# Gated linear attention layer with squared-ReLU MLP and RMS norms

A Trainium2 kernel in Tile, and a series of changes to it. Each change is traced through the code, then its result is given.

The kernel loads `xT` and the weights, splits most fp32 operands into a high and a low F32R part, and builds most products from three accumulating matmuls in PSUM. For each of 4 heads it forms the decay in `gate`, scales queries and keys around a chunk midpoint, and carries the state over eight 128-token chunks, while `pairs` mixes in projections of this and neighbouring heads. The output projection, the second norm, the feed-forward blocks and the final norm follow. `run(False)` is the fast path; a flag computed from the decay range decides whether `run(True)` recomputes everything inside `tc.If`. Tile pools with per-tag slot counts and tracked dependencies order all engines, and a manual edge on each `x1[t]` load holds it behind the last head's gating product into the first half of `og[7]`.

## The reference

~~~python
import jax, jax.numpy as jnp
from jax import lax
import numpy as np
D_MODEL = 1024
BATCH = 1
SEQ = 1024
DEPTH = 1
N_MIXERS = 2
D_FF = 4 * D_MODEL
EPS = 1e-6
GLA_HEADS = 4
GLA_DK = D_MODEL // 2
GLA_DV = D_MODEL
GLA_HEAD_K = GLA_DK // GLA_HEADS
GLA_HEAD_V = GLA_DV // GLA_HEADS
GLA_GATE_RANK = 16
GLA_GATE_NORM = 16.0
GLA_CHUNK = 64
GLA_IN = 2 * GLA_DK + 2 * GLA_DV + GLA_GATE_RANK
FOX_HEADS = 16
FOX_HEAD_DIM = D_MODEL // FOX_HEADS
FOX_BLOCK = 128
FOX_IN = 3 * D_MODEL + FOX_HEADS + D_MODEL
kernel_name = "gla_fox_interleaved_hybrid"
def rms_norm(x, g):
    xf = x.astype(jnp.float32)
    y = xf * lax.rsqrt(jnp.mean(xf * xf, axis=-1, keepdims=True) + EPS)
    return (y * g.astype(jnp.float32)).astype(x.dtype)
def sqrelu_mlp(h, w1, w2):
    return jnp.square(jax.nn.relu(h @ w1)) @ w2
def gla_mixer(h, w_in, w_gk_up, b_gk, g_onorm, w_out):
    B, S, _ = h.shape
    C = GLA_CHUNK
    N = S // C
    proj = h @ w_in
    q, k, v, r, gk_low = jnp.split(
        proj, [GLA_DK, 2 * GLA_DK, 2 * GLA_DK + GLA_DV, 2 * GLA_DK + 2 * GLA_DV], axis=-1)
    log_a = jax.nn.log_sigmoid((gk_low @ w_gk_up + b_gk).astype(jnp.float32)) / GLA_GATE_NORM
    def to_chunks(t, dh):
        return t.astype(jnp.float32).reshape(B, N, C, GLA_HEADS, dh).transpose(1, 0, 3, 2, 4)
    qc = to_chunks(q, GLA_HEAD_K) * (GLA_HEAD_K ** -0.5)
    kc = to_chunks(k, GLA_HEAD_K)
    vc = to_chunks(v, GLA_HEAD_V)
    gc = to_chunks(log_a, GLA_HEAD_K)
    causal = jnp.tril(jnp.ones((C, C), dtype=bool))
    def step(state, inp):
        qb, kb, vb, gb = inp
        b = jnp.cumsum(gb, axis=-2)
        o_inter = jnp.einsum('bhck,bhkv->bhcv', qb * jnp.exp(b), state)
        diff = b[:, :, :, None, :] - b[:, :, None, :, :]
        decay = jnp.exp(jnp.where(causal[:, :, None], diff, -jnp.inf))
        attn = jnp.einsum('bhik,bhjk,bhijk->bhij', qb, kb, decay)
        o_intra = jnp.einsum('bhij,bhjv->bhiv', attn, vb)
        b_last = b[:, :, -1:, :]
        k_dec = kb * jnp.exp(b_last - b)
        state = state * jnp.exp(b_last[:, :, 0, :])[..., None] + jnp.einsum('bhck,bhcv->bhkv', k_dec, vb)
        return state, o_inter + o_intra
    state0 = jnp.zeros((B, GLA_HEADS, GLA_HEAD_K, GLA_HEAD_V), jnp.float32)
    _, o = lax.scan(step, state0, (qc, kc, vc, gc))
    o = o.transpose(1, 0, 3, 2, 4).reshape(B, S, GLA_HEADS, GLA_HEAD_V).astype(h.dtype)
    o = rms_norm(o, g_onorm).reshape(B, S, GLA_DV)
    return (o * jax.nn.silu(r)) @ w_out
def fox_mixer(h, w_in, b_f, g_q, g_k, w_out):
    B, S, _ = h.shape
    H, Dh = FOX_HEADS, FOX_HEAD_DIM
    nb = S // FOX_BLOCK
    proj = h @ w_in
    q, k, v, f_logit, o_gate = jnp.split(
        proj, [D_MODEL, 2 * D_MODEL, 3 * D_MODEL, 3 * D_MODEL + H], axis=-1)
    q = rms_norm(q.reshape(B, S, H, Dh), g_q).transpose(0, 2, 1, 3)
    k = rms_norm(k.reshape(B, S, H, Dh), g_k).transpose(0, 2, 1, 3)
    v = v.reshape(B, S, H, Dh).transpose(0, 2, 1, 3)
    log_f = jax.nn.log_sigmoid((f_logit + b_f).astype(jnp.float32))
    c = jnp.cumsum(log_f, axis=1).transpose(0, 2, 1)
    scale = Dh ** -0.5
    key_pos = jnp.arange(S)
    q_blocks = q.reshape(B, H, nb, FOX_BLOCK, Dh).transpose(2, 0, 1, 3, 4)
    c_blocks = c.reshape(B, H, nb, FOX_BLOCK).transpose(2, 0, 1, 3)
    def attend(args):
        qb, cq, blk = args
        s = jnp.einsum('bhqd,bhkd->bhqk', qb, k).astype(jnp.float32) * scale
        s = s + cq[..., None] - c[:, :, None, :]
        q_pos = blk * FOX_BLOCK + jnp.arange(FOX_BLOCK)
        s = jnp.where(key_pos[None, :] <= q_pos[:, None], s, -jnp.inf)
        p = jax.nn.softmax(s, axis=-1)
        return jnp.einsum('bhqk,bhkd->bhqd', p.astype(v.dtype), v)
    o = lax.map(attend, (q_blocks, c_blocks, jnp.arange(nb)))
    o = o.transpose(1, 0, 3, 2, 4).reshape(B, S, D_MODEL)
    return (o * jax.nn.sigmoid(o_gate)) @ w_out
def setup_inputs(seed: int = 0) -> dict:
    key = jax.random.key(seed)
    ks = jax.random.split(key, 24)
    f32 = jnp.float32
    nrm = lambda k, shape, fan_in: jax.random.normal(k, shape, f32) * (fan_in ** -0.5)
    gain = lambda k, n: 1.0 + 0.05 * jax.random.normal(k, (n,), f32)
    return {
        "x": jax.random.normal(ks[0], (BATCH, SEQ, D_MODEL), f32),
        "l0_norm_mix": gain(ks[1], D_MODEL),
        "l0_w_in": nrm(ks[2], (D_MODEL, GLA_IN), D_MODEL),
        "l0_w_gk_up": nrm(ks[3], (GLA_GATE_RANK, GLA_DK), GLA_GATE_RANK),
        "l0_b_gk": 0.1 * jax.random.normal(ks[4], (GLA_DK,), f32),
        "l0_g_onorm": gain(ks[5], GLA_HEAD_V),
        "l0_w_out": nrm(ks[6], (GLA_DV, D_MODEL), GLA_DV),
        "l0_norm_ffn": gain(ks[7], D_MODEL),
        "l0_w_ff1": nrm(ks[8], (D_MODEL, D_FF), D_MODEL),
        "l0_w_ff2": nrm(ks[9], (D_FF, D_MODEL), D_FF),
        "l1_norm_mix": gain(ks[10], D_MODEL),
        "l1_w_in": nrm(ks[11], (D_MODEL, FOX_IN), D_MODEL),
        "l1_b_f": jax.random.uniform(ks[12], (FOX_HEADS,), f32, 1.0, 5.0),
        "l1_g_q": gain(ks[13], FOX_HEAD_DIM),
        "l1_g_k": gain(ks[14], FOX_HEAD_DIM),
        "l1_w_out": nrm(ks[15], (D_MODEL, D_MODEL), D_MODEL),
        "l1_norm_ffn": gain(ks[16], D_MODEL),
        "l1_w_ff1": nrm(ks[17], (D_MODEL, D_FF), D_MODEL),
        "l1_w_ff2": nrm(ks[18], (D_FF, D_MODEL), D_FF),
        "final_norm": gain(ks[19], D_MODEL),
    }
def reference(x, l0_norm_mix, l0_w_in, l0_w_gk_up, l0_b_gk, l0_g_onorm, l0_w_out,
              l0_norm_ffn, l0_w_ff1, l0_w_ff2,
              l1_norm_mix, l1_w_in, l1_b_f, l1_g_q, l1_g_k, l1_w_out,
              l1_norm_ffn, l1_w_ff1, l1_w_ff2, final_norm):
    layers = (
        (l0_norm_mix, (l0_w_in, l0_w_gk_up, l0_b_gk, l0_g_onorm, l0_w_out), l0_norm_ffn, l0_w_ff1, l0_w_ff2),
        (l1_norm_mix, (l1_w_in, l1_b_f, l1_g_q, l1_g_k, l1_w_out), l1_norm_ffn, l1_w_ff1, l1_w_ff2),
    )
    mixers = (gla_mixer, fox_mixer)
    for i in range(DEPTH):
        norm_mix, mix_params, norm_ffn, w1, w2 = layers[i]
        x = x + mixers[i % N_MIXERS](rms_norm(x, norm_mix), *mix_params)
        x = x + sqrelu_mlp(rms_norm(x, norm_ffn), w1, w2)
    return rms_norm(x, final_norm)
_drawn_inputs = setup_inputs
def setup_inputs(seed=0):
    import zlib
    import numpy as np
    out = dict(_drawn_inputs(seed))
    spreads = {}
    factors = {}
    for name, (base, spread) in spreads.items():
        noise = np.random.default_rng([zlib.crc32(name.encode()), seed]).standard_normal(out[name].shape)
        drawn = base * np.exp(spread * noise) if base else spread * noise
        out[name] = __import__('jax').numpy.asarray(drawn.astype(out[name].dtype))
    for name, factor in factors.items():
        out[name] = (out[name] * factor).astype(out[name].dtype)
    return out
~~~

## The kernel

This version passes the check below.

~~~python
from contextlib import ExitStack
import concourse.bass as bass
import concourse.tile as tile
from concourse import mybir
from concourse._compat import with_exitstack
from concourse.masks import make_identity
F32 = mybir.dt.float32
F32R = mybir.dt.float32r
BF16 = mybir.dt.bfloat16
U16 = mybir.dt.uint16
I32 = mybir.dt.int32
AF = mybir.ActivationFunctionType
ALU = mybir.AluOpType
P = 128
T = 1024
D = 1024
KT = D // P
TT = T // P
H = 4
DV = 256
FF = 4096
NF = FF // P
EPS = 1e-6
GN = 1.0 / 16.0
QS = 128.0 ** -0.5
MID = 63
LEVELS = (64, 32, 16, 8, 4, 2, 1)
RANGE = 960.0
def order_after(tc, inst, other):
    tc.add_manual_dep(
        inst.ins, other.ins.name,
        mybir.DependencyInfo(mybir.DependencyClass.Sync, mybir.DependencyReason.DATA),
        reason="memory of the earlier phase",
    )
def pairs(a, b, span=None):
    n, m = span or len(a), len(b)
    i = j = 0
    while i < len(a) or j < m:
        if j * n <= i * m and j < m or i == len(a):
            b[j]()
            j += 1
        else:
            a[i]()
            i += 1
@with_exitstack
def hybrid_trunk(ctx: ExitStack, tc: tile.TileContext, x, xT, w_head, w_r, w_gk, w_up,
                 w_out, w_ff1, w_ff2, vecs, g_fin, out):
    nc = tc.nc
    act, dve, pe, pool = nc.scalar, nc.vector, nc.tensor, nc.gpsimd
    sb = ctx.enter_context(tc.tile_pool(name="sb", bufs=1))
    ps = ctx.enter_context(tc.tile_pool(name="ps", bufs=1, space=bass.MemoryType.PSUM))
    act.preload_act_table_set("natural_log_exp_and_others")
    BUFS = dict(big=4, raw=2, w8=3, v8=2, qk=5, og=8, L=2, t4=3, at=1, t2=1, c4=2,
                S=1, Shl=1, on=2, wup=1, st=8, mm=4, gl=4)
    SHAPE = dict(big=[P, 8, 512], raw=[P, 1024], w8=[P, 2, 1024], v8=[P, 2, 1024], qk=[P, 1024],
                 og=[P, 1024], L=[P, 2, 512], t4=[P, 2, 512], at=[P, 512], t2=[P, 2, 512],
                 c4=[P, 1024], S=[P, DV], Shl=[P, 2, DV], on=[P, DV], wup=[P, 512], st=[P, 8],
                 mm=[P, 512], gl=[P, 512])
    count = [0]
    def new(tag, dtype=F32):
        count[0] += 1
        pool_ = ps if tag in ("mm", "gl") else sb
        return pool_.tile(SHAPE[tag], dtype, tag=tag, bufs=BUFS[tag], name=f"{tag}{count[0]}")
    def f32(ap):
        return ap.bitcast(F32)
    def flat(ap):
        return ap.rearrange("p a b -> p (a b)")
    def mm(o, w, m, start, stop):
        pe.matmul(o, w, m, start=start, stop=stop)
    def mm3(o, whi, wlo, mhi, mlo, start, stop):
        mm(o, whi, mhi, start, False)
        mm(o, whi, mlo, False, False)
        mm(o, wlo, mhi, False, stop)
    def split(hi, lo, src):
        act.activation(hi, src, AF.Copy)
        dve.tensor_tensor(lo, src, f32(hi), op=ALU.subtract)
    vec = sb.tile([P, 30], F32, name="vec")
    nc.scalar.dma_start(vec[:, 0:22], vecs)
    g_mix, b_gk, g_on, g_ffn = vec[:, 0:8], vec[:, 8:12], vec[:, 12:14], vec[:, 14:22]
    one, eps, nb_gk = vec[:, 22:23], vec[:, 23:24], vec[:, 24:28]
    pool.memset(one, 1.0)
    pool.memset(eps, EPS)
    pool.tensor_scalar(nb_gk, b_gk, -1.0, None, op0=ALU.mult)
    ident = sb.tile([P, P], F32, name="ident")
    make_identity(nc, ident)
    ones = sb.tile([P, P], F32, name="ones")
    pool.memset(ones, 1.0)
    cmask = sb.tile([P, 1, P], F32, name="cmask")
    pool.memset(cmask, 1.0)
    pool.affine_select(cmask[:, 0, :], cmask[:, 0, :], [[1, P]], ALU.is_ge, 0.0, base=0, channel_multiplier=-1)
    top = sb.tile([P, 8 * H], F32, name="top")
    def rstd_of(y, ss, n, cnt):
        m, t = new("st")[:, 0:n], new("st")[:, 0:n]
        act.activation(y, ss, AF.Ln, scale=1.0 / cnt, bias=eps)
        act.activation(y, y, AF.Exp, scale=-0.5)
        dve.tensor_scalar(m, ss, -0.5 / cnt, -0.5 * EPS, op0=ALU.mult, op1=ALU.add)
        if n == 1:
            dve.scalar_tensor_tensor(t, y, y, m, op0=ALU.mult, op1=ALU.mult)
        else:
            dve.tensor_tensor(t, y, y, op=ALU.mult)
            dve.tensor_tensor(t, t, m, op=ALU.mult)
        dve.scalar_tensor_tensor(y, t, 1.5, y, op0=ALU.add, op1=ALU.mult)
    def bc(ap, shape):
        return ap.to_broadcast(shape)
    def unit(src, tag="w8", cuts=1):
        raw = new("raw")
        hl = new(tag, F32R)
        with tc.high_priority():
            n = 1024 // cuts
            for c in range(cuts):
                cs = slice(c * n, (c + 1) * n)
                nc.sync.dma_start(raw[:, cs], src[:, cs])
                split(hl[:, 0, cs], hl[:, 1, cs], raw[:, cs])
        return hl
    def run(general):
        stat = {n: sb.tile([P, w], F32, tag=n, bufs=1, name=f"{n}{int(general)}")
                for n, w in dict(ss1=8, rstd1=8, ss2=8, rstd2=8, ss3=16, rstd3=8).items()}
        ss1, rstd1, ss2, rstd2, ss3, rstd3 = (stat[n] for n in ("ss1", "rstd1", "ss2", "rstd2", "ss3", "rstd3"))
        xs = [[new("big", F32R) for hl in range(2)] for hf in range(2)]
        def X(hf, hl, kt):
            return xs[hf][hl][:, kt, :]
        def xtok(t, hl, kt):
            return xs[t // 4][hl][:, kt, (t % 4) * P:(t % 4) * P + P]
        def load_x(kt):
            raw = new("og")
            g = g_mix[:, kt:kt + 1]
            for hf in range(2):
                r = raw[:, hf * 512:(hf + 1) * 512]
                if kt == 0:
                    nc.sync.dma_start(r, xT[kt * P:(kt + 1) * P, hf * 512:(hf + 1) * 512])
                elif hf == 0:
                    nc.sync.dma_start(raw, xT[kt * P:(kt + 1) * P, :])
                dve.tensor_scalar(X(hf, 0, kt), r, g, None, op0=ALU.mult)
                dve.scalar_tensor_tensor(X(hf, 1, kt), r, g, f32(X(hf, 0, kt)), op0=ALU.mult, op1=ALU.subtract)
        pq = [new("mm") for _ in range(2)]
        pk = [new("mm") for _ in range(2)]
        pv = [new("gl") for _ in range(4)]
        u = None
        for kt in range(KT):
            load_x(kt)
            if kt % 2 == 0:
                u = unit(w_head[0, kt // 2], cuts=2 if kt == 0 else 1)
            w = [u[:, hl, (kt % 2) * 512:(kt % 2) * 512 + 512] for hl in range(2)]
            st, sp = kt == 0, kt == KT - 1
            for hf in range(2):
                for o, c0 in ((pq, 0), (pk, P)):
                    mm3(o[hf], w[0][:, c0:c0 + P], w[1][:, c0:c0 + P], X(hf, 0, kt), X(hf, 1, kt), st, sp)
                for t in range(4 * hf, 4 * hf + 4):
                    o = pv[t // 2][:, (t % 2) * DV:(t % 2) * DV + DV]
                    mm3(o, xtok(t, 0, kt), xtok(t, 1, kt), w[0][:, 256:512], w[1][:, 256:512],
                        st and t % 2 == 0, sp and t % 2 == 1)
        for t in range(TT):
            xr = new("og")
            nc.sync.dma_start(xr, x[t * P:(t + 1) * P, :])
            act.activation(xr, xr, AF.Square, accum_out=ss1[:, t:t + 1])
        rstd_of(rstd1, ss1, 8, D)
        rbc = new("c4")
        for hf in range(2):
            dg = new("t2")[:, 0, :]
            pb = new("gl")
            for c in range(4):
                cs = slice(c * P, c * P + P)
                dve.tensor_scalar(dg[:, cs], ident, rstd1[:, hf * 4 + c:hf * 4 + c + 1], None, op0=ALU.mult)
                mm(pb[:, cs], ones, dg[:, cs], True, True)
            act.activation(rbc[:, hf * 512:(hf + 1) * 512], pb, AF.Copy)
        def half(hf):
            return slice(hf * 512, hf * 512 + 512)
        def evac_q(dst, hf, p_, scale):
            if scale is None:
                dve.tensor_tensor(dst[:, half(hf)], p_, rbc[:, half(hf)], op=ALU.mult)
            else:
                dve.scalar_tensor_tensor(dst[:, half(hf)], p_, scale, rbc[:, half(hf)], op0=ALU.mult, op1=ALU.mult)
        def evac_v(v8, t, p_):
            c = t % 4
            dst = [v8[:, hl, c * DV:(c + 1) * DV] for hl in range(2)]
            act.activation(dst[0], p_, AF.Copy, scale=rstd1[:, t:t + 1])
            dve.scalar_tensor_tensor(dst[1], p_, rstd1[:, t:t + 1], f32(dst[0]), op0=ALU.mult, op1=ALU.subtract)
        q, k, A, v, og = {}, {}, {}, {}, {}
        q[0], k[0] = new("qk"), new("qk")
        for hf in range(2):
            evac_q(q[0], hf, pq[hf], QS)
            evac_q(k[0], hf, pk[hf], None)
        for hf in range(2):
            v[0, hf] = new("v8", F32R)
            for t in range(4 * hf, 4 * hf + 4):
                evac_v(v[0, hf], t, pv[t // 2][:, (t % 2) * DV:(t % 2) * DV + DV])
        wgr = new("og")
        nc.sync.dma_start(wgr[:, 0:128], w_gk)
        wgs = new("og", F32R)
        wgr3 = wgr[:, 0:128].rearrange("p (k r) -> p k r", r=16)
        wgs5 = wgs.rearrange("p (k g b r) -> p k g b r", k=8, g=4, b=2)
        for g in range(4):
            split(wgs5[:, :, g, 0, :], wgs5[:, :, g, 1, :], wgr3)
        wur = new("og")
        for g in range(8):
            nc.sync.dma_start(wur[g * 16:(g + 1) * 16, 0:512], w_up)
        wus = new("wup", F32R)
        act.activation(wus, wur[:, 0:512], AF.Copy)
        for r0 in (32, 96):
            rs = slice(r0, r0 + 32)
            dve.tensor_tensor(wus[rs, :], wur[rs, 0:512], f32(wus[rs, :]), op=ALU.subtract)
        gk = new("c4", F32R)
        for hf in range(2):
            pg = new("mm")
            for kt in range(KT):
                for hl in range(2):
                    mm(pg, wgs[:, kt * P:(kt + 1) * P], X(hf, hl, kt), kt == 0 and hl == 0, kt == KT - 1 and hl == 1)
            tg = new("t2")[:, 0, :]
            dve.tensor_tensor(tg, pg, rbc[:, half(hf)], op=ALU.mult)
            act.activation(gk[:, half(hf)], tg, AF.Copy)
            dve.tensor_tensor(gk[64:128, half(hf)], tg[64:128, :], f32(gk[64:128, half(hf)]), op=ALU.subtract)
        ops = {}
        state = {}
        def gate(h, hf):
            if hf == 0:
                A[h] = new("qk")
            zp = new("gl")
            mm(zp, wus[:, h * P:(h + 1) * P], gk[:, half(hf)], True, True)
            lr = new("t2")
            l, r = lr[:, 0, :], lr[:, 1, :]
            act.activation(l, zp, AF.Abs, bias=b_gk[:, h:h + 1])
            act.activation(l, l, AF.Exp, scale=-1.0)
            act.activation(l, l, AF.Ln, bias=one)
            act.activation(r, zp, AF.Relu, scale=-1.0, bias=nb_gk[:, h:h + 1])
            dve.tensor_tensor(r, r, l, op=ALU.add)
            ah = A[h][:, half(hf)]
            for c in range(4):
                cs = slice(c * P, c * P + P)
                dve.tensor_tensor_scan(ah[:, cs], ones, r[:, cs], 0.0, op0=ALU.mult, op1=ALU.add)
        def chunks(ap):
            return ap.rearrange("p (c t) -> p c t", t=P)
        def prep_fast(h, hf):
            a = chunks(A[h][:, half(hf)])
            L = new("L")
            lq, lk = L[:, 0, :], L[:, 1, :]
            dve.tensor_tensor(chunks(lq), a, bc(a[:, :, MID:MID + 1], [P, 4, P]), op=ALU.subtract)
            act.activation(lk, lq, AF.Exp, scale=GN)
            act.activation(lq, lq, AF.Exp, scale=-GN)
            e = state[h, hf] = new("st")
            e3 = e.rearrange("p (b c) -> p b c", b=2)
            act.activation(e3[:, 0, :].unsqueeze(2), a[:, :, MID:MID + 1], AF.Exp, scale=-GN)
            pool.tensor_copy(e3[:, 1, :].unsqueeze(2), chunks(lq)[:, :, P - 1:P])
            pool.tensor_copy(top[:, 8 * h + 4 * hf:8 * h + 4 * hf + 4].unsqueeze(2), a[:, :, P - 1:P])
            dve.tensor_tensor(lq, lq, q[h][:, half(hf)], op=ALU.mult)
            dve.tensor_tensor(lk, lk, k[h][:, half(hf)], op=ALU.mult)
            ops[h, hf] = lq, lk
        def scores_fast(h, hf):
            lq, lk = ops[h, hf]
            dp = new("gl")
            for c in range(4):
                cs = slice(c * P, c * P + P)
                mm(dp[:, cs], lk[:, cs], lq[:, cs], True, True)
            at = new("at")
            dve.tensor_tensor(chunks(at), chunks(dp), bc(cmask, [P, 4, P]), op=ALU.mult)
            finish_prep(h, hf, at, lq, lk)
        def finish_prep(h, hf, at, lq, lk):
            ah, qb, kd = (new("t4", F32R) for _ in range(3))
            split(ah[:, 0, :], ah[:, 1, :], at)
            split(qb[:, 0, :], qb[:, 1, :], lq)
            kp = new("gl")
            for c in range(4):
                cs = slice(c * P, c * P + P)
                pe.transpose(kp[:, cs], lk[:, cs], ident)
            split(kd[:, 0, :], kd[:, 1, :], kp)
            ops[h, hf] = ah, qb, kd
        def prep_general(h, hf):
            a = A[h][:, half(hf)]
            qh, kh = q[h][:, half(hf)], k[h][:, half(hf)]
            at = new("at")
            pool.memset(at, 0.0)
            dp = new("gl")
            for c in range(4):
                cs = slice(c * P, c * P + P)
                mm(dp[:, cs], kh[:, cs], qh[:, cs], True, True)
            dve.copy_predicated(chunks(at), bc(ident.bitcast(I32).unsqueeze(1), [P, 4, P]), chunks(dp))
            for s in LEVELS:
                nb = 64 // s
                L = new("L")
                lq, lk = L[:, 0, :], L[:, 1, :]
                a3 = a.rearrange("p (n t) -> p n t", t=2 * s)
                d3 = lq.rearrange("p (n t) -> p n t", t=2 * s)
                q3 = qh.rearrange("p (n t) -> p n t", t=2 * s)
                dve.tensor_tensor(d3, a3, bc(a3[:, :, s - 1:s], [P, 4 * nb, 2 * s]), op=ALU.subtract)
                act.activation(d3[:, :, s:], d3[:, :, s:], AF.Exp, scale=-GN)
                act.activation(d3[:, :, :s], d3[:, :, :s], AF.Exp, scale=GN)
                dve.tensor_tensor(lk, lq, kh, op=ALU.mult)
                dve.tensor_tensor(d3[:, :, s:], d3[:, :, s:], q3[:, :, s:], op=ALU.mult)
                lp = new("gl")
                for c in range(4):
                    mm(lp[:, c * 64:(c + 1) * 64], lk[:, c * P:(c + 1) * P], d3[:, c * nb:(c + 1) * nb, s:], True, True)
                a4 = at.rearrange("p (c n t) -> p c n t", c=4, t=2 * s)[:, :, :, s:]
                m4 = bc(level_mask[s].bitcast(U16).rearrange("p o (n t) -> p o n t", t=s), [P, 4, nb, s])
                dve.copy_predicated(a4, m4, lp[:, 0:256].rearrange("p (c n t) -> p c n t", c=4, t=s))
            L = new("L")
            lq, lk = L[:, 0, :], L[:, 1, :]
            act.activation(lq, a, AF.Exp, scale=-GN)
            e = state[h, hf] = new("st")
            e3 = e.rearrange("p (b c) -> p b c", b=2)
            pool.memset(e3[:, 0, :], 1.0)
            pool.tensor_copy(e3[:, 1, :].unsqueeze(2), chunks(lq)[:, :, P - 1:P])
            dve.tensor_tensor(lq, lq, qh, op=ALU.mult)
            dve.tensor_tensor(chunks(lk), chunks(a), bc(chunks(a)[:, :, P - 1:P], [P, 4, P]), op=ALU.subtract)
            act.activation(lk, lk, AF.Exp, scale=GN)
            dve.tensor_tensor(lk, lk, kh, op=ALU.mult)
            finish_prep(h, hf, at, lq, lk)
        def chunk(h, c):
            hf, cc = c // 4, c % 4
            (ah, qb, kd), v8 = ops[h, hf], v[h, hf]
            ks = slice(cc * P, cc * P + P)
            vs = slice(cc * DV, cc * DV + DV)
            o_, s_ = new("gl"), None
            o = o_[:, 0:DV]
            if c > 0:
                S = state[h, "S"]
                mm3(o, qb[:, 0, ks], qb[:, 1, ks], S[:, 0, :], S[:, 1, :], True, False)
            mm3(o, ah[:, 0, ks], ah[:, 1, ks], v8[:, 0, vs], v8[:, 1, vs], c == 0, True)
            if c < TT - 1:
                s_ = o_[:, DV:2 * DV]
                mm3(s_, kd[:, 0, ks], kd[:, 1, ks], v8[:, 0, vs], v8[:, 1, vs], True, True)
                e = state[h, hf].rearrange("p (b c) -> p b c", b=2)
                if general:
                    g_here, g_next = e[:, 1, cc:cc + 1], None
                else:
                    en = state[h, (c + 1) // 4].rearrange("p (b c) -> p b c", b=2)
                    g_here, g_next = state.get((h, "g")), new("st")[:, 0:1]
                    pool.tensor_tensor(g_next, e[:, 1, cc:cc + 1], en[:, 0, (c + 1) % 4:(c + 1) % 4 + 1], op=ALU.mult)
                    state[h, "g"] = g_next
                if c == 0:
                    state[h, "Z"] = new("S")
                    dve.tensor_copy(state[h, "Z"], s_)
                else:
                    dve.scalar_tensor_tensor(state[h, "Z"], state[h, "Z"], g_here, s_, op0=ALU.mult, op1=ALU.add)
                S = state[h, "S"] = new("Shl", F32R)
                Z = state[h, "Z"]
                if general:
                    split(S[:, 0, :], S[:, 1, :], Z)
                else:
                    act.activation(S[:, 0, :], Z, AF.Copy, scale=g_next)
                    dve.scalar_tensor_tensor(S[:, 1, :], Z, g_next, f32(S[:, 0, :]), op0=ALU.mult, op1=ALU.subtract)
            if c == 0:
                og[2 * h], og[2 * h + 1] = new("og"), new("og")
            ss = new("st")
            on = ops["on", c % 2] = new("on")
            act.activation(on, o, AF.Square, accum_out=ss[:, 0:1])
            rstd_of(ss[:, 1:2], ss[:, 0:1], 1, DV)
            act.activation(on, o, AF.Copy, scale=ss[:, 1:2])
        def chunk_out(h, c):
            on = ops["on", c % 2]
            tp = new("gl")
            for j in range(2):
                pe.transpose(tp[:, j * P:(j + 1) * P], on[:, j * P:(j + 1) * P], ident)
            for j in range(2):
                act.activation(og[2 * h + j][:, c * P:(c + 1) * P], tp[:, j * P:(j + 1) * P], AF.Copy,
                               scale=g_on[:, j:j + 1])
        def gla_steps(h):
            if general:
                return [[lambda: gate(h, 0)], [lambda: gate(h, 1)]] + [
                    f for hf in range(2) for f in
                    [[lambda hf=hf: prep_general(h, hf)]] +
                    [[lambda c=c: chunk(h, c), lambda c=c: chunk_out(h, c)] for c in range(4 * hf, 4 * hf + 4)]]
            return [[lambda: gate(h, 0), lambda: gate(h, 1)],
                    [lambda: prep_fast(h, 0)],
                    [lambda: scores_fast(h, 0), lambda: prep_fast(h, 1)],
                    [lambda: chunk(h, 0)],
                    [lambda: chunk(h, 1), lambda: chunk_out(h, 0)],
                    [lambda: chunk(h, 2), lambda: chunk_out(h, 1)],
                    [lambda: chunk(h, 3), lambda: chunk_out(h, 2)],
                    [lambda: scores_fast(h, 1), lambda: chunk_out(h, 3)],
                    [lambda: chunk(h, 4)],
                    [lambda: chunk(h, 5), lambda: chunk_out(h, 4)],
                    [lambda: chunk(h, 6), lambda: chunk_out(h, 5)],
                    [lambda: chunk(h, 7), lambda: chunk_out(h, 6)],
                    [lambda: chunk_out(h, 7)]]
        def proj(box, u, hf, part):
            if part == 0:
                box["p"] = new("mm")
            for kt in range(4 * part, 4 * part + 4):
                ws = slice(kt * P, (kt + 1) * P)
                mm3(box["p"], u[:, 0, ws], u[:, 1, ws], X(hf, 0, kt), X(hf, 1, kt), kt == 0, kt == KT - 1)
            return box["p"]
        def q_steps(h):
            box = {}
            def go(which, hf, part):
                if hf == 0 and part == 0:
                    box["u"] = unit(w_head[h, which])
                    (q, k)[which][h] = new("qk")
                p_ = proj(box, box["u"], hf, part)
                if part == 1:
                    evac_q((q, k)[which][h], hf, p_, (QS, None)[which])
            return [lambda w=w, hf=hf, part=part: go(w, hf, part)
                    for w in range(2) for hf in range(2) for part in range(2)]
        def v_steps(h):
            box = {}
            def go(t):
                if t == 0:
                    box["u"] = [unit(w_head[h, 2]), unit(w_head[h, 3])]
                if t % 4 == 0:
                    v[h, t // 4] = new("v8", F32R)
                p_ = new("mm")
                for kt in range(KT):
                    u = box["u"][kt // 4]
                    ws = slice((kt % 4) * DV, (kt % 4 + 1) * DV)
                    mm3(p_[:, 0:DV], xtok(t, 0, kt), xtok(t, 1, kt), u[:, 0, ws], u[:, 1, ws], kt == 0, kt == KT - 1)
                evac_v(v[h, t // 4], t, p_[:, 0:DV])
            return [lambda t=t: go(t) for t in range(TT)]
        def r_steps(h):
            box = {}
            def go(j, hf, part):
                if hf == 0 and part == 0:
                    box[j] = unit(w_r[2 * h + j])
                p_ = proj(box, box[j], hf, part)
                if part == 1:
                    re = new("t2")
                    rr, e = re[:, 0, :], re[:, 1, :]
                    dve.tensor_tensor(rr, p_, rbc[:, half(hf)], op=ALU.mult)
                    act.activation(e, rr, AF.Exp, scale=-1.0)
                    act.activation(e, e, AF.Ln, bias=one)
                    act.activation(e, e, AF.Exp, scale=-1.0)
                    dve.tensor_tensor(rr, rr, e, op=ALU.mult)
                    o = og[2 * h + j][:, half(hf)]
                    return dve.tensor_tensor(o, o, rr, op=ALU.mult)
            return [lambda j=j, hf=hf, part=part: go(j, hf, part)
                    for hf in range(2) for j in range(2) for part in range(2)]
        def all_of(fs):
            return lambda: [f() for f in fs]
        vs = {h: v_steps(h) for h in range(1, H)}
        fill = {0: q_steps(1) + vs[1][:4],
                1: vs[1][4:] + q_steps(2) + r_steps(0) + vs[2][:4],
                2: vs[2][4:] + q_steps(3) + r_steps(1) + vs[3][:4],
                3: vs[3][4:] + r_steps(2)}
        for h in range(H):
            pairs([all_of(fs) for fs in gla_steps(h)], fill[h])
        last = [f() for f in r_steps(3)][3]
        if not general:
            over = new("st")
            dve.tensor_reduce(over[:, 0:1], top, axis=mybir.AxisListType.X, op=ALU.max)
            dve.tensor_scalar(over[:, 1:2], over[:, 0:1], RANGE, None, op0=ALU.is_gt)
            pf = new("gl")
            mm(pf[:, 0:1], ones, over[:, 1:2], True, True)
            dve.tensor_copy(flag, pf[:, 0:1])
        ogs = [[new("big", F32R) for hl in range(2)] for hf in range(2)]
        for hf in range(2):
            for i in range(8):
                split(ogs[hf][0][:, i, :], ogs[hf][1][:, i, :], og[i][:, half(hf)])
        x1 = {}
        wtags = ["w8", "w8", "w8", "v8", "v8"]
        wn = [0]
        def unit2(src):
            wn[0] += 1
            return unit(src, wtags[(wn[0] - 1) % 5])
        def out_proj(hf, dh, units):
            for c in range(4):
                t = hf * 4 + c
                if t not in x1:
                    x1[t] = new("qk") if t < 5 else flat(new("L" if t < 7 else "t4"))
                    order_after(tc, nc.sync.dma_start(x1[t], x[t * P:(t + 1) * P, :]), last)
                p_ = new("mm")
                ks = slice(c * P, c * P + P)
                for kt in range(KT):
                    u = units[kt // 2]
                    ws = slice((kt % 2) * 512, (kt % 2) * 512 + 512)
                    mm3(p_, ogs[hf][0][:, kt, ks], ogs[hf][1][:, kt, ks], u[:, 0, ws], u[:, 1, ws],
                        kt == 0, kt == KT - 1)
                xd = x1[t][:, half(dh)]
                dve.tensor_tensor(xd, p_, xd, op=ALU.add)
        x1t = {}
        def X1(hf, hl, kt):
            if hf == 0:
                return x1t[0, hl, kt // 2][:, half(kt % 2)]
            return x1t[1, hl][:, kt, :]
        def norm2(hf):
            xn = []
            for c in range(4):
                t = hf * 4 + c
                xt = flat(new("t4")) if c < 2 else new("c4")
                act.activation(xt, x1[t], AF.Square, accum_out=ss2[:, t:t + 1])
                rstd_of(rstd2[:, t:t + 1], ss2[:, t:t + 1], 1, D)
                dve.tensor_scalar(xt, x1[t], rstd2[:, t:t + 1], None, op0=ALU.mult)
                xn.append(xt)
            for kt in range(KT):
                if hf == 0 and kt % 2 == 0:
                    x1t[0, 0, kt // 2], x1t[0, 1, kt // 2] = new("og", F32R), new("og", F32R)
                elif hf == 1 and kt == 0:
                    x1t[1, 0], x1t[1, 1] = new("big", F32R), new("big", F32R)
                p_ = new("gl")
                for c in range(4):
                    pe.transpose(p_[:, c * P:(c + 1) * P], xn[c][:, kt * P:(kt + 1) * P], ident)
                hi, lo = X1(hf, 0, kt), X1(hf, 1, kt)
                act.activation(hi, p_, AF.Copy, scale=g_ffn[:, kt:kt + 1])
                dve.scalar_tensor_tensor(lo, p_, g_ffn[:, kt:kt + 1], f32(hi), op0=ALU.mult, op1=ALU.subtract)
        wo0 = [unit2(w_out[i]) for i in range(4)]
        out_proj(0, 0, wo0)
        wo1 = [unit2(w_out[4 + i]) for i in range(4)]
        out_proj(0, 1, wo1)
        norm2(0)
        out_proj(1, 1, wo1)
        wo0 = [unit2(w_out[i]) for i in range(4)]
        out_proj(1, 0, wo0)
        norm2(1)
        gfin = None
        NB = NF // 2
        for b in range(NB):
            u1 = [unit2(w_ff1[2 * b + f]) for f in range(2)]
            a = new("big", F32R).rearrange("p (f l h) t -> p f l h t", f=2, l=2)
            for hf in range(2):
                rs = new("t2" if hf == 0 else "t4")
                for f in range(2):
                    p_ = new("mm")
                    for kt in range(KT):
                        ws = slice(kt * P, (kt + 1) * P)
                        mm3(p_, u1[f][:, 0, ws], u1[f][:, 1, ws], X1(hf, 0, kt), X1(hf, 1, kt), kt == 0, kt == KT - 1)
                    r = rs[:, f, :]
                    act.activation(r, p_, AF.Relu)
                    dve.tensor_tensor(r, r, r, op=ALU.mult)
                    split(a[:, f, 0, hf, :], a[:, f, 1, hf, :], r)
            u2 = [unit2(w_ff2[2 * b + f]) for f in range(2)]
            if b == NB - 1:
                gfin = new("c4")
                nc.sync.dma_start(gfin, g_fin)
            for t in range(TT):
                ks = slice((t % 4) * P, (t % 4) * P + P)
                y = new("og") if b == NB - 1 else None
                for dh in range(2):
                    p_ = new("mm")
                    for f in range(2):
                        mm3(p_, a[:, f, 0, t // 4, ks], a[:, f, 1, t // 4, ks],
                            u2[f][:, 0, half(dh)], u2[f][:, 1, half(dh)], f == 0, f == 1)
                    xd = x1[t][:, half(dh)]
                    dve.tensor_tensor(xd, p_, xd, op=ALU.add)
                    if b == NB - 1:
                        act.activation(y[:, half(dh)], xd, AF.Square, accum_out=ss3[:, 2 * t + dh:2 * t + dh + 1])
                if b == NB - 1:
                    ss = ss3[:, 2 * t:2 * t + 1]
                    dve.tensor_tensor(ss, ss, ss3[:, 2 * t + 1:2 * t + 2], op=ALU.add)
                    rstd_of(rstd3[:, t:t + 1], ss, 1, D)
                    for dh in range(2):
                        dve.scalar_tensor_tensor(y[:, half(dh)], x1[t][:, half(dh)], rstd3[:, t:t + 1],
                                                 gfin[:, half(dh)], op0=ALU.mult, op1=ALU.mult)
                        nc.sync.dma_start(out[t * P:(t + 1) * P, half(dh)], y[:, half(dh)])
    flag = sb.tile([P, 1], I32, name="flag")
    run(False)
    go_general = nc.values_load(flag[0:1, 0:1], min_val=0, max_val=P)
    with tc.If(go_general > 0):
        level_mask = {}
        masks = new("on").bitcast(BF16)
        pool.memset(masks, 1.0)
        for n, s in enumerate(LEVELS):
            nb = 64 // s
            m = masks[:, n * 64:(n + 1) * 64].unsqueeze(1)
            mv = m.rearrange("p o (b t) -> p (o b) t", t=s)
            pool.affine_select(mv, mv, [[-2 * s, nb], [0, s]], ALU.is_ge, 0.0, base=0, channel_multiplier=1)
            pool.affine_select(mv, mv, [[2 * s, nb], [0, s]], ALU.is_ge, 0.0, base=s - 1, channel_multiplier=-1)
            level_mask[s] = m
        run(True)
def lay_out(inputs):
    import numpy as np
    def f(name):
        return np.asarray(inputs[name])
    x = f("x").reshape(T, D)
    w_in = f("l0_w_in")
    wq, wk, wv, wr, wg = (w_in[:, a:b] for a, b in ((0, 512), (512, 1024), (1024, 2048), (2048, 3072), (3072, 3088)))
    def stat(w):
        return w.reshape(KT, P, -1).transpose(1, 0, 2)
    w_head = np.empty((H, 4, P, 1024), np.float32)
    h0 = np.concatenate([wq[:, :P], wk[:, :P], wv[:, :DV]], axis=1)
    w_head[0] = h0.reshape(4, 2, P, 512).transpose(0, 2, 1, 3).reshape(4, P, 1024)
    for h in range(1, H):
        w_head[h, 0] = stat(wq[:, h * P:(h + 1) * P]).reshape(P, 1024)
        w_head[h, 1] = stat(wk[:, h * P:(h + 1) * P]).reshape(P, 1024)
        w_head[h, 2:] = wv[:, h * DV:(h + 1) * DV].reshape(2, 4, P, DV).transpose(0, 2, 1, 3).reshape(2, P, 1024)
    w_r = wr.reshape(KT, P, 8, P).transpose(2, 1, 0, 3).reshape(8, P, 1024)
    w_out = f("l0_w_out").reshape(4, 2, P, 2, 512).transpose(3, 0, 2, 1, 4).reshape(8, P, 1024)
    w_ff1 = f("l0_w_ff1").reshape(KT, P, NF, P).transpose(2, 1, 0, 3).reshape(NF, P, 1024)
    w_ff2 = f("l0_w_ff2").reshape(NF, P, 1024)
    vecs = np.concatenate([f("l0_norm_mix").reshape(8, P).T, f("l0_b_gk").reshape(4, P).T,
                           f("l0_g_onorm").reshape(2, P).T, f("l0_norm_ffn").reshape(8, P).T], axis=1)
    arrays = dict(
        x=x, xT=x.T, w_head=w_head, w_r=w_r, w_gk=stat(wg).reshape(P, 128), w_up=f("l0_w_gk_up"),
        w_out=w_out, w_ff1=w_ff1, w_ff2=w_ff2, vecs=vecs,
        g_fin=np.broadcast_to(f("final_norm").reshape(1, D), (P, D)),
    )
    return {n: np.ascontiguousarray(a) for n, a in arrays.items()}
def kernel(**inputs):
    import concourse.bacc as bacc
    from concourse.bass_utils import run_bass_kernel_spmd
    arrays = lay_out(inputs)
    nc = bacc.Bacc("TRN2", target_bir_lowering=False, num_devices=1)
    args = {n: nc.dram_tensor(f"in_{n}", a.shape, mybir.dt.from_np(a.dtype), kind="ExternalInput").ap()
            for n, a in arrays.items()}
    args["out"] = nc.dram_tensor("out_y", (T, D), F32, kind="ExternalOutput").ap()
    with tile.TileContext(nc) as tc:
        hybrid_trunk(tc, **args)
    r = run_bass_kernel_spmd(nc, [{f"in_{n}": a for n, a in arrays.items()}], core_ids=[0])
    return r.results[0]["out_y"].reshape(1, T, D)
~~~

## The check

Each version is built for the chip and then run in the instruction-level simulator with its race detector on. The run must end, and the outputs must be finite and agree with the reference within bounds. A version can fail by a data race (a PSUM bank conflict among them), a semaphore race, a deadlock, NaN or inf, wrong values, a read of memory that it has not written, or a refusal by the build. The simulator fills memory that was never written with NaN and refuses most reads of bytes that still belong to an earlier tile. Tile gives a tile its slot at its first write; tiles of one tag take their slots in the order in which the code first writes them, while other ready work may be reordered; a deadlock over slots is found when the kernel is built.

## Change 1, to the kernel above

This one passes the check and is taken as given; some later changes start from it.

~~~diff
--- before.py
+++ after.py
@@ -26,12 +26,10 @@
 MID = 63
 LEVELS = (64, 32, 16, 8, 4, 2, 1)
 RANGE = 960.0
-def order_after(tc, inst, other):
-    tc.add_manual_dep(
-        inst.ins, other.ins.name,
-        mybir.DependencyInfo(mybir.DependencyClass.Sync, mybir.DependencyReason.DATA),
-        reason="memory of the earlier phase",
-    )
+def order_after(tc, inst, other, wait=True):
+    kind = mybir.DependencyClass.Sync if wait else mybir.DependencyClass.NoSync
+    tc.add_manual_dep(inst.ins, other.ins.name, mybir.DependencyInfo(kind, mybir.DependencyReason.DATA),
+                      reason="order of phases")
 def pairs(a, b, span=None):
     n, m = span or len(a), len(b)
     i = j = 0
~~~

## Change 2, on top of change 1

~~~diff
--- before.py
+++ after.py
@@ -100,6 +100,7 @@
         dve.scalar_tensor_tensor(y, t, 1.5, y, op0=ALU.add, op1=ALU.mult)
     def bc(ap, shape):
         return ap.to_broadcast(shape)
+    dma = {}
     def unit(src, tag="w8", cuts=1):
         raw = new("raw")
         hl = new(tag, F32R)
@@ -107,7 +108,7 @@
             n = 1024 // cuts
             for c in range(cuts):
                 cs = slice(c * n, (c + 1) * n)
-                nc.sync.dma_start(raw[:, cs], src[:, cs])
+                dma["unit"] = nc.sync.dma_start(raw[:, cs], src[:, cs])
                 split(hl[:, 0, cs], hl[:, 1, cs], raw[:, cs])
         return hl
     def run(general):
@@ -119,15 +120,21 @@
             return xs[hf][hl][:, kt, :]
         def xtok(t, hl, kt):
             return xs[t // 4][hl][:, kt, (t % 4) * P:(t % 4) * P + P]
-        def load_x(kt):
-            raw = new("og")
+        xraw = {}
+        def load_x(kt, halves):
+            if 0 in halves:
+                xraw[kt] = new("og")
+            raw = xraw[kt]
             g = g_mix[:, kt:kt + 1]
-            for hf in range(2):
+            for hf in halves:
                 r = raw[:, hf * 512:(hf + 1) * 512]
+                d = None
                 if kt == 0:
-                    nc.sync.dma_start(r, xT[kt * P:(kt + 1) * P, hf * 512:(hf + 1) * 512])
+                    d = nc.sync.dma_start(r, xT[kt * P:(kt + 1) * P, hf * 512:(hf + 1) * 512])
                 elif hf == 0:
-                    nc.sync.dma_start(raw, xT[kt * P:(kt + 1) * P, :])
+                    d = nc.sync.dma_start(raw, xT[kt * P:(kt + 1) * P, :])
+                if d is not None and "unit" in dma:
+                    order_after(tc, d, dma["unit"], wait=False)
                 dve.tensor_scalar(X(hf, 0, kt), r, g, None, op0=ALU.mult)
                 dve.scalar_tensor_tensor(X(hf, 1, kt), r, g, f32(X(hf, 0, kt)), op0=ALU.mult, op1=ALU.subtract)
         pq = [new("mm") for _ in range(2)]
@@ -135,9 +142,16 @@
         pv = [new("gl") for _ in range(4)]
         u = None
         for kt in range(KT):
-            load_x(kt)
-            if kt % 2 == 0:
-                u = unit(w_head[0, kt // 2], cuts=2 if kt == 0 else 1)
+            if kt == 0:
+                with tc.high_priority():
+                    load_x(0, (0,))
+                u = unit(w_head[0, 0], cuts=2)
+                with tc.high_priority():
+                    load_x(0, (1,))
+            else:
+                if kt % 2 == 0:
+                    u = unit(w_head[0, kt // 2])
+                load_x(kt, (0, 1))
             w = [u[:, hl, (kt % 2) * 512:(kt % 2) * 512 + 512] for hl in range(2)]
             st, sp = kt == 0, kt == KT - 1
             for hf in range(2):
@@ -155,7 +169,7 @@
         rbc = new("c4")
         for hf in range(2):
             dg = new("t2")[:, 0, :]
-            pb = new("gl")
+            pb = new("mm")
             for c in range(4):
                 cs = slice(c * P, c * P + P)
                 dve.tensor_scalar(dg[:, cs], ident, rstd1[:, hf * 4 + c:hf * 4 + c + 1], None, op0=ALU.mult)
~~~

The change reorders the opening loads of `xT` and `w_head` with priorities and NoSync edges, and moves `pb` from tag `gl` to `mm`. Two things are to be checked: whether the edge to `dma["unit"]` is valid when `run(True)` begins inside `tc.If`, and whether `pb` can get an `mm` slot before `evac_q` has read `pq` and `pk` using `rbc`.

`dma` is created in `hybrid_trunk`, so at the start of `run(True)` its entry is the load of `w_ff2[31]`, traced before `tc.If`. The edge has `wait=False`, hence NoSync, and points back to an instruction outside the block. Instructions inside the `If` are not interleaved with those outside, so the edge puts the whole block behind that load, which agrees with the traced order, and it holds.

`mm=4` gives four slots. `pq` takes two and `pk` two, first written by the matmuls of kt 0. Their last readers are the four `evac_q` calls, and each reads `rbc[:, half(hf)]`. `rbc` is written by `act.activation(rbc[:, hf * 512:(hf + 1) * 512], pb, AF.Copy)`, and `pb` is now the fifth `mm` tile.

With four slots held and none free, the first `mm(pb[:, cs], ones, dg[:, cs], True, True)` cannot start. `rbc` half 0 then stays unwritten, `evac_q` for hf 0 waits on it, and `pq[0]` and `pk[0]` are never released. The first `dg` keeps the single `t2` slot, so the second `dg` stalls too. The circle is closed and the build deadlocks.

Verdict: it deadlocks.

Result: the version deadlocked.

~~~text
DeadlockException: Deadlock detected!
Tile t242_501 (needed by I-503, InstTensorScalarPtr from kernel.py::175) is waiting for a slot of tag 't2' of pool 'sb' (bufs=1); all of that tag's slots are held by t240_490.
Tile mm41_491 (needed by I-493, InstMatmult from kernel.py::67) is waiting for a slot of tag 'mm' of pool 'ps' (bufs=4); all of that tag's slots are held by mm5_89, mm6_90, mm7_91, mm8_92.
Tile w8133_967 (needed by I-969, InstActivation from kernel.py::73) is waiting for a slot of tag 'w8' of pool 'sb' (bufs=3); all of that tag's slots are held by w8131_962, w858_604, w896_787.
Tile raw205_1464 (needed by I-1466, InstDMACopy from kernel.py::111) is waiting for a slot of tag 'raw' of pool 'sb' (bufs=2); all of that tag's slots are held by raw132_966, raw182_1347.
[cut]
~~~

## Change 3, to the kernel above

~~~diff
--- before.py
+++ after.py
@@ -50,10 +50,10 @@
     sb = ctx.enter_context(tc.tile_pool(name="sb", bufs=1))
     ps = ctx.enter_context(tc.tile_pool(name="ps", bufs=1, space=bass.MemoryType.PSUM))
     act.preload_act_table_set("natural_log_exp_and_others")
-    BUFS = dict(big=4, raw=2, w8=3, v8=2, qk=5, og=8, L=2, t4=3, at=1, t2=1, c4=2,
+    BUFS = dict(big=4, raw=2, w8=3, v8=2, qk=5, og=8, L=2, t4=3, at=1, t2=2, c4=2,
                 S=1, Shl=1, on=2, wup=1, st=8, mm=4, gl=4)
     SHAPE = dict(big=[P, 8, 512], raw=[P, 1024], w8=[P, 2, 1024], v8=[P, 2, 1024], qk=[P, 1024],
-                 og=[P, 1024], L=[P, 2, 512], t4=[P, 2, 512], at=[P, 512], t2=[P, 2, 512],
+                 og=[P, 1024], L=[P, 2, 512], t4=[P, 2, 512], at=[P, 512], t2=[P, 512],
                  c4=[P, 1024], S=[P, DV], Shl=[P, 2, DV], on=[P, DV], wup=[P, 512], st=[P, 8],
                  mm=[P, 512], gl=[P, 512])
     count = [0]
@@ -156,8 +156,8 @@
         rstd_of(rstd1, ss1, 8, D)
         rbc = new("c4")
         for hf in range(2):
-            dg = new("t2")[:, 0, :]
-            pb = new("gl")
+            dg = new("t2")
+            pb = new("mm")
             for c in range(4):
                 cs = slice(c * P, c * P + P)
                 dve.tensor_scalar(dg[:, cs], ident, rstd1[:, hf * 4 + c:hf * 4 + c + 1], None, op0=ALU.mult)
@@ -205,7 +205,7 @@
             for kt in range(KT):
                 for hl in range(2):
                     mm(pg, wgs[:, kt * P:(kt + 1) * P], X(hf, hl, kt), kt == 0 and hl == 0, kt == KT - 1 and hl == 1)
-            tg = new("t2")[:, 0, :]
+            tg = new("t2")
             dve.tensor_tensor(tg, pg, rbc[:, half(hf)], op=ALU.mult)
             act.activation(gk[:, half(hf)], tg, AF.Copy)
             dve.tensor_tensor(gk[64:128, half(hf)], tg[64:128, :], f32(gk[64:128, half(hf)]), op=ALU.subtract)
@@ -216,8 +216,7 @@
                 A[h] = new("qk")
             zp = new("gl")
             mm(zp, wus[:, h * P:(h + 1) * P], gk[:, half(hf)], True, True)
-            lr = new("t2")
-            l, r = lr[:, 0, :], lr[:, 1, :]
+            l, r = new("t2"), new("t2")
             act.activation(l, zp, AF.Abs, bias=b_gk[:, h:h + 1])
             act.activation(l, l, AF.Exp, scale=-1.0)
             act.activation(l, l, AF.Ln, bias=one)
@@ -410,8 +409,7 @@
                     box[j] = unit(w_r[2 * h + j])
                 p_ = proj(box, box[j], hf, part)
                 if part == 1:
-                    re = new("t2")
-                    rr, e = re[:, 0, :], re[:, 1, :]
+                    rr, e = new("t2"), new("t2")
                     dve.tensor_tensor(rr, p_, rbc[:, half(hf)], op=ALU.mult)
                     act.activation(e, rr, AF.Exp, scale=-1.0)
                     act.activation(e, e, AF.Ln, bias=one)
@@ -503,13 +501,12 @@
             u1 = [unit2(w_ff1[2 * b + f]) for f in range(2)]
             a = new("big", F32R).rearrange("p (f l h) t -> p f l h t", f=2, l=2)
             for hf in range(2):
-                rs = new("t2" if hf == 0 else "t4")
                 for f in range(2):
                     p_ = new("mm")
                     for kt in range(KT):
                         ws = slice(kt * P, (kt + 1) * P)
                         mm3(p_, u1[f][:, 0, ws], u1[f][:, 1, ws], X1(hf, 0, kt), X1(hf, 1, kt), kt == 0, kt == KT - 1)
-                    r = rs[:, f, :]
+                    r = new("t2" if (2 * hf + f) % 3 != 2 else "at")
                     act.activation(r, p_, AF.Relu)
                     dve.tensor_tensor(r, r, r, op=ALU.mult)
                     split(a[:, f, 0, hf, :], a[:, f, 1, hf, :], r)
~~~

The change makes the `t2` tiles single-width and gives them two slots, moves `pb` to tag `mm`, and spreads the feed-forward scratch over `t2` and `at`. Two things are to be checked: whether an `mm` slot comes free for `pb` while `pq` and `pk` await `rbc`, and whether the two `t2` slots suffice for the pairs held live in `gate` and `r_steps`.

`mm=4`, and `pq` and `pk` together take all four slots from the matmuls of kt 0 onwards. They are released only after `evac_q`, which multiplies each by `rbc[:, half(hf)]`. `rbc` comes from the copy of `pb`, and `pb = new("mm")` is a fifth tile of the same tag. Its first matmul needs a slot, a slot needs an `evac_q`, that `evac_q` needs `rbc`, and `rbc` needs that matmul. Four slots are held and no event outside this circle frees one.

`t2` now has 2 slots of `[P, 512]`. In `gate`, `l` ends at `dve.tensor_tensor(r, r, l, op=ALU.add)` and `r` at the four scans, so two are live. In `r_steps`, `e` ends at the product into `rr` and `rr` at the product into `o`, again two. Each pair is written within one call, and the feed-forward puts only entries 0, 1 and 3 in `t2`. Two slots suffice, and both `dg` tiles can be written as well.

The circle on `mm` stands alone, and the kernel deadlocks at the first `pb` matmul.

Verdict: it deadlocks.

Result: the version deadlocked.

~~~text
DeadlockException: Deadlock detected!
Tile mm41_491 (needed by I-493, InstMatmult from kernel.py::69) is waiting for a slot of tag 'mm' of pool 'ps' (bufs=4); all of that tag's slots are held by mm5_89, mm6_90, mm7_91, mm8_92.
Tile w8135_969 (needed by I-971, InstActivation from kernel.py::75) is waiting for a slot of tag 'w8' of pool 'sb' (bufs=3); all of that tag's slots are held by w8133_964, w858_604, w898_789.
Tile raw209_1468 (needed by I-1470, InstDMACopy from kernel.py::112) is waiting for a slot of tag 'raw' of pool 'sb' (bufs=2); all of that tag's slots are held by raw134_968, raw186_1351.
If the tiles on a line above must be live at the same time, raise bufs= for their tag or give some of them another tag.
  line 588, in kernel: with tile.TileContext(nc) as tc:
~~~

## Change 4, on top of change 1

~~~diff
--- before.py
+++ after.py
@@ -100,6 +100,7 @@
         dve.scalar_tensor_tensor(y, t, 1.5, y, op0=ALU.add, op1=ALU.mult)
     def bc(ap, shape):
         return ap.to_broadcast(shape)
+    dma = {}
     def unit(src, tag="w8", cuts=1):
         raw = new("raw")
         hl = new(tag, F32R)
@@ -107,7 +108,7 @@
             n = 1024 // cuts
             for c in range(cuts):
                 cs = slice(c * n, (c + 1) * n)
-                nc.sync.dma_start(raw[:, cs], src[:, cs])
+                dma["unit"] = nc.sync.dma_start(raw[:, cs], src[:, cs])
                 split(hl[:, 0, cs], hl[:, 1, cs], raw[:, cs])
         return hl
     def run(general):
@@ -119,15 +120,21 @@
             return xs[hf][hl][:, kt, :]
         def xtok(t, hl, kt):
             return xs[t // 4][hl][:, kt, (t % 4) * P:(t % 4) * P + P]
-        def load_x(kt):
-            raw = new("og")
+        xraw = {}
+        def load_x(kt, halves):
+            if 0 in halves:
+                xraw[kt] = new("og")
+            raw = xraw[kt]
             g = g_mix[:, kt:kt + 1]
-            for hf in range(2):
+            for hf in halves:
                 r = raw[:, hf * 512:(hf + 1) * 512]
+                d = None
                 if kt == 0:
-                    nc.sync.dma_start(r, xT[kt * P:(kt + 1) * P, hf * 512:(hf + 1) * 512])
+                    d = nc.sync.dma_start(r, xT[kt * P:(kt + 1) * P, hf * 512:(hf + 1) * 512])
                 elif hf == 0:
-                    nc.sync.dma_start(raw, xT[kt * P:(kt + 1) * P, :])
+                    d = nc.sync.dma_start(raw, xT[kt * P:(kt + 1) * P, :])
+                if d is not None and "unit" in dma:
+                    order_after(tc, d, dma["unit"], wait=False)
                 dve.tensor_scalar(X(hf, 0, kt), r, g, None, op0=ALU.mult)
                 dve.scalar_tensor_tensor(X(hf, 1, kt), r, g, f32(X(hf, 0, kt)), op0=ALU.mult, op1=ALU.subtract)
         pq = [new("mm") for _ in range(2)]
@@ -135,9 +142,16 @@
         pv = [new("gl") for _ in range(4)]
         u = None
         for kt in range(KT):
-            load_x(kt)
-            if kt % 2 == 0:
-                u = unit(w_head[0, kt // 2], cuts=2 if kt == 0 else 1)
+            if kt == 0:
+                with tc.high_priority():
+                    load_x(0, (0,))
+                u = unit(w_head[0, 0], cuts=2)
+                with tc.high_priority():
+                    load_x(0, (1,))
+            else:
+                if kt % 2 == 0:
+                    u = unit(w_head[0, kt // 2])
+                load_x(kt, (0, 1))
             w = [u[:, hl, (kt % 2) * 512:(kt % 2) * 512 + 512] for hl in range(2)]
             st, sp = kt == 0, kt == KT - 1
             for hf in range(2):
~~~

The change splits `load_x` by halves, raises the priority of the first loads, and adds NoSync edges from `xT` loads to the last weight load recorded in `dma["unit"]`. Two things are to be checked: whether the slots of `og` and `raw` can be granted in the new order of first writes, and whether the first edge in `run(True)` may name an instruction traced before `tc.If`.

`og` has 8 slots and `raw` 2. `load_x` calls `new("og")` only when 0 is in `halves`, so kt 0 to 7 take eight `og` tiles in kt order. Units come at kt 0, 2, 4 and 6, so swapping `unit` and `load_x` mixes two tags and keeps the order inside each. The third and fourth `raw` tiles wait for the splits of the first and second, which write two of the three `w8` slots. The split of the fourth waits for the matmuls of kt 0 and 1, whose `xT` loads stand behind no weight load of their run but that of `w_head[0, 0]`. Each wait points backwards, so every slot is granted.

`dma` lives in `hybrid_trunk`. It is empty at the first load of `run(False)`, and the test on the key skips the edge. At the start of `run(True)` it names the load of `w_ff2[31]`. That edge is NoSync, an order drawn at compile time, and the contents of `tc.If` are never interleaved with outside work, so the edge puts the whole block behind the named load, which was traced before it. The next `unit` replaces the entry with a load inside the block.

Verdict: it passes the check.

Result: the version passed the check.

## Change 5, on top of change 4

~~~diff
--- before.py
+++ after.py
@@ -108,7 +108,7 @@
             n = 1024 // cuts
             for c in range(cuts):
                 cs = slice(c * n, (c + 1) * n)
-                dma["unit"] = nc.sync.dma_start(raw[:, cs], src[:, cs])
+                nc.sync.dma_start(raw[:, cs], src[:, cs])
                 split(hl[:, 0, cs], hl[:, 1, cs], raw[:, cs])
         return hl
     def run(general):
~~~

The change stops `unit` from recording its load in `dma["unit"]`, which leaves the dictionary empty. Two things are to be checked: whether the test `"unit" in dma` in `load_x` keeps the missing key from being read in both runs, and whether the `xT` loads into `og` and the weight loads into `raw` are correct in any relative order without the NoSync edges.

The expression `dma["unit"]` is now read at one place, inside `if d is not None and "unit" in dma:`. The assignment in `unit` was the only writer of the key, so the dictionary is empty throughout `run(False)` and `run(True)`. The test is false each time, the body is not entered, and no missing key is read.

An `xT` load writes an `og` tile, and its readers are `dve.tensor_scalar` and `dve.scalar_tensor_tensor`, which form `X(hf, 0, kt)` and `X(hf, 1, kt)`. A weight load writes a `raw` tile, read by `split`. The tags differ, so no load touches bytes of the other kind, and Tile makes each reader wait for its own load. The Trainium skill's DMA page names that completion semaphore as what proves the data has landed, whatever the queue order. The eight `xT` tiles fit the 8 `og` slots, so they need nothing from `raw`. The two `raw` slots are freed by splits; of the four units of head 0, only the fourth needs `w8` space from the matmuls of kt 0 and 1, and their `xT` loads need no later unit. Any relative order gives the same values.

Verdict: it passes the check.

Result: the version passed the check.
